# A change to a kernel

A Trainium2 kernel in raw Bass. Each change is traced through the code before it is run; then its result is given, and at the end why.

## The inputs

From the reference program:

~~~python
D_MODEL = 1024
BATCH = 1
SEQ = 512
DEPTH = 1
CHUNK = 64
SGU_BLOCK = 128
D_A = 1024
A_GROUPS = 8
A_GROUP_DIM = D_A // A_GROUPS
D_B = 1024
POOL_WINDOWS = (2, 4, 8, 16)
B_GROUPS = len(POOL_WINDOWS)
B_GROUP_DIM = D_B // B_GROUPS
D_C = 1024
CONV_WIDTH = 3
N_BRANCH = 3
SPLIT_SIZES = (D_A, D_A, D_A, D_B, D_B, D_C, D_C, D_C, D_C, N_BRANCH * D_MODEL)
N_IN = sum(SPLIT_SIZES)
SPLIT_OFFSETS = tuple(int(o) for o in np.cumsum(SPLIT_SIZES)[:-1])
RMS_EPS = 1e-6
LN_EPS = 1e-5
DEPTH_2 = 2
N_EVEN = (DEPTH_2 + 1) // 2
N_ODD = DEPTH_2 // 2
EPS = 1e-6
W_A = 1024
S5_GROUP = 16
S5_GROUPS = W_A // S5_GROUP
S5_STATE = 64
S5_DT_MIN = 1e-3
S5_DT_MAX = 1e-1
W_B = 1024
CONV_K = 31
EV_INNER = W_A + W_B
EV_IN = 2 * W_A + 3 * W_B
GLA_HEADS = 4
GLA_DV = 2048
GLA_DK = GLA_DV // 2
GLA_HK = GLA_DK // GLA_HEADS
GLA_HV = GLA_DV // GLA_HEADS
GLA_LOWRANK = 16
GLA_TAU = 16.0
GLA_CHUNK = 64
OD_IN = 2 * GLA_DK + 2 * GLA_DV + GLA_LOWRANK
_drawn_inputs = setup_inputs
def setup_inputs(seed=0):
    out = dict(first_inputs(seed))
    for name, value in second_inputs(seed + 1).items():
        if name != "x":
            out[name + "_2"] = value
    return out
def setup_inputs(seed=0):
    import zlib
    import numpy as np
    out = dict(_drawn_inputs(seed))
    spreads = {}
    factors = {'sgu_ln_g': 4.017,
     'sgu_ln_b': 8.0,
     'sgu_b': 3.22,
     'pool_b': 8.0,
     'conv_b': 8.0,
     's5_lambda_re_2': 200.0,
     's5_b_glu_2': 8.0,
     'conv_ln_b_2': 3.204,
     's5_lambda_im_2': 28.376,
     's5_log_dt_2': 30.528,
     's5_b_re_2': 38.88,
     's5_b_im_2': 39.656,
     's5_c_re_2': 39.024,
     's5_c_im_2': 38.84}
    for name, (base, spread) in spreads.items():
        noise = np.random.default_rng([zlib.crc32(name.encode()), seed]).standard_normal(out[name].shape)
        drawn = base * np.exp(spread * noise) if base else spread * noise
        out[name] = __import__('jax').numpy.asarray(drawn.astype(out[name].dtype))
    for name, factor in factors.items():
        out[name] = (out[name] * factor).astype(out[name].dtype)
    return out
~~~

## The kernel

This version passes the check below. Parts that the changes do not touch are left out, as marked.

~~~python
from contextlib import ExitStack
import numpy as np
import concourse.bass as bass
from concourse import mybir
F32 = mybir.dt.float32
F32R = mybir.dt.float32r
U32 = mybir.dt.uint32
ALU = mybir.AluOpType
ACT = mybir.ActivationFunctionType
P = 128
SEQ = 512
D = 1024
KT = D // P
TT = SEQ // P
NC = 512
RING = 4
# ... lines 17 to 32 left out
HK = 256
HV = 512
# ... lines 35 to 37 left out
LR_HALF = 64
# ... lines 39 to 45 left out
VEC = {n: i for i, n in enumerate(
# ... lines 47 to 125 left out
N_STATIC = _sum(1, len(JOBS))
# ... lines 127 to 142 left out
def loaded(h, at, last=False):
    before = 16 * transfers(N_STATIC - RING) + 32
    return h * 80 + before + {V_AT: 16, R_AT: 32, QK_AT: 48 if last else 64, QK_AT + 4: 80}[at]
W_IN = {n: i * D for i, n in enumerate(
    ["a_u", "a_v", "a_z", "b_p", "b_z", "c_h", "c_b", "c_c", "c_z", "g0", "g1", "g2"])}
EV_IN = {n: i * D for i, n in enumerate(["a_in", "a_z2", "b_val", "b_gate", "b_z2"])}
class Order:
    def __init__(self, eng, sem):
        self.eng, self.sem, self.n, self.base = eng, sem, 0, 0
# ... lines 152 to 155 left out
    def wait(self, n=None):
        self.eng.wait_ge(self.sem, self.base + (self.n if n is None else n))
def three_branch_s5_gla_kernel(nc, a, out):
    ctx = ExitStack()
    with ctx:
# ... lines 161 to 168 left out
        for name, size in (("WR", 16384), ("WH", 16384), ("WL", 16384), ("HH", 16384), ("HL", 16384),
# ... lines 170 to 177 left out
        WH = put("WH", "WH", [RING, 2, NC], F32R)
        WL = put("WL", "WL", [RING, 2, NC], F32R)
# ... lines 180 to 182 left out
        YL = put("YL", "YL", [KT, SEQ], F32R)
# ... lines 184 to 204 left out
        PRL = put("PRL", "WL", [P], skip=12288)
        PRS = put("PRS", "WL", [32], skip=12800)
# ... lines 207 to 225 left out
        STAT = put("STAT", "SMALL", [4, 4], skip=272)
        BNA = put("BNA", "SMALL", [4, 2], skip=336)
        EPS = put("EPS", "SMALL", [2], skip=368)
# ... lines 229 to 241 left out
        XST = put("XST", "SMALL", [10, TT])
# ... lines 243 to 256 left out
        S = put("S", "YH", [2, PAIRS, NCH])
        YT = put("YT", "R3", [T4, D])
        YO = put("YO", "R2", [TT, D])
        YO2 = put("YO2", "R2", [TT, D])
# ... lines 261 to 270 left out
        PROW1 = put("PROW1", "R4", [D])
        YG2 = put("YG2", "R5", [TT, D])
        JUNK2 = put("JUNK2", "YL", [2, NC])
# ... lines 274 to 293 left out
        PS = ctx.enter_context(nc.psum_tensor("PS", [P, 8, NC], F32))
# ... lines 295 to 301 left out
        w_hi, w_lo, weights_used = sem("w_hi"), sem("w_lo"), sem("weights_used")
# ... lines 303 to 339 left out
            "e_abs", "g_scan", "e_q", "e_ke", "e_d", "dec_in", "qd_done", "kx_done", "qx_done"))
        lr_out, g_out, sc_out, xs_out, o_out, sm_out = (sem(n) for n in (
            "lr_out", "g_out", "sc_out", "xs_out", "o_out", "sm_out"))
        on_done, ot_out = sem("on_done"), sem("ot_out")
        qk_copied, v_copied, r_copied = (sem(n) for n in (
            "qk_copied", "v_copied", "r_copied"))
        g_read, ats_copied, sq_sum, y2_add = (sem(n) for n in (
            "g_read", "ats_copied", "sq_sum", "y2_add"))
        o_sq, o_std, o_f, o_hi, o_lo, rr_in = (sem(n) for n in (
            "o_sq", "o_std", "o_f", "o_hi", "o_lo", "rr_in"))
        y2_zero = sem("y2_zero")
        ng_in = sem("ng_in")
        x_turned, lr_copied, grow_in = sem("x_turned"), sem("lr_copied"), sem("grow_in")
        v_lo, ats_hi, ats_lo, xs_hi, xs_lo = (sem(n) for n in ("v_lo", "ats_hi", "ats_lo", "xs_hi", "xs_lo"))
        sq5, std5, fin, fin_out, prow1_in = sem("sq5"), sem("std5"), sem("fin"), sem("fin_out"), sem("prow1_in")
        xg_half, x_sums, x_base, x_left, x_sum = (sem(n) for n in (
            "xg_half", "x_sums", "x_base", "x_left", "x_sum"))
        halves_done, y2_half, yg_done = sem("halves_done"), sem("y2_half"), sem("yg_done")
        def col(name, kt, n=1):
            c = 8 * VEC[name] + kt
            return PRM[:, c:c + n]
        def by_chunk(dram):
            return dram.rearrange("(c t) d -> c t d", t=T4)
        def chunked(v, back=False):
            if back:
                return v.rearrange("p (c t) -> p t c", t=T4)
            return v.rearrange("p (t c) -> p c t", t=T4)
        def tokens(dram):
            return dram.rearrange("(t p) d -> p t d", p=P)
        def correction(b, ri, q, slot):
            seg = S[:, :, FB * b:FB * b + FB, :].rearrange("p r g (s j) -> p r g s j", j=SEG_CH)
            shape = [P, FB, SEG - 1, SEG_CH - 1]
            return (FIX[:, slot], seg[:, ri, :, 1:SEG, 0:SEG_CH - 1],
                    TAB[:, q, FB * b:FB * b + FB, 0:SEG_CH - 1].unsqueeze(2).to_broadcast(shape),
                    seg[:, ri ^ q, :, 0:SEG - 1, SEG_CH - 1:SEG_CH].to_broadcast(shape),
                    ALU.subtract if (ri, q) == (0, 1) else ALU.add)
        x_d = tokens(a["x"][0])
        ctx.enter_context(nc.allow_non_contiguous_dma(reason="small S5 tables, loaded once"))
        block = ctx.enter_context(nc.Block())
        A, B = [PS[:, m, :] for m in range(4)], [PS[:, 4 + m, :] for m in range(4)]
# ... lines 380 to 385 stand in the diff
            return LWHL[:, :, :].rearrange("p k (m c) -> p k m c", m=2)[:, :, :, c0:c0 + LOWRANK]
        def pair_scores(i):
            return B[2 + i // 3][:, (i % 3) * P:(i % 3 + 1) * P]
        pair_groups = ((0, B[2][:, 0:3 * P], slice(1, 4)), (1, B[3][:, 0:2 * P], slice(5, 7)), (1, B[3][:, 2 * P:3 * P], slice(9, 10)))
        diagonal = slice(0, BLOCKS, 4)
        @block.sync
        def _(sp):
            def halves_out(dst, src, which):
                for g in range(2):
                    half = slice(64 * g, 64 * g + 64)
                    sp.dma_start(dst[half, :, half], src(half)).then_inc(which, 16)
            def chunk(n, src, first=False):
                slot = n % RING
                if summed(n - RING):
                    sp.wait_ge(w_neg, n - RING - SUM_FROM + 1)
                elif n >= RING:
                    sp.wait_ge(w_lo, n - RING + 1)
                if n in PAIRED:
                    for b in range(2):
                        sp.dma_start(WR[:, slot, :, 256 * b:256 * b + 256],
                                     src[:, D * b:D * b + 256].rearrange("(k p) n -> p k n", p=P)).then_inc(w_loaded[slot], 16)
                    return
                sp.dma_start(WR[:, slot, :, :], src.rearrange("(k p) n -> p k n", p=P)).then_inc(w_loaded[slot], 16)
            def c_tables():
                for i, name in enumerate(("s5_c_re_2", "s5_c_im_2", "s5_c_re_2")):
                    sp.dma_start(CRAW[:, :, i, :], a[name][0].rearrange("(t x) p n -> (x p) t n", x=8)).then_inc(c_in, 16)
            def unit(name, src, col0, cols=NC):
                for q in range(4):
                    chunk(chunks_before(name) + q, src[q * 2 * P:(q + 1) * 2 * P, col0:col0 + cols])
            def vg_unit(i):
                unit(f"b_vg.{i}", ev_in, EV_IN["b_val"] + 256 * i, D + 256)
            def section(name, src, col0, rows=D):
                n0 = chunks_before(name + ".0")
                per = rows // (2 * P)
                if summed(n0 + 4) or summed(n0 - 4):
                    for u in range(2):
                        for q in range(per):
                            chunk(n0 + u * per + q, src[q * 2 * P:(q + 1) * 2 * P, col0 + u * NC:col0 + (u + 1) * NC])
                    return
                with sp.Fori(0, 2) as u:
                    for q in range(per):
                        slot = q % RING
                        sp.wait_ge(w_lo, u * per + (n0 + q - RING + 1))
# ... lines 429 to 463 left out
            for m in (d_wt[:, 0], d_wt[:, 1], d_g[:, 0], d_g[:, 1], d_tm):
                for g in range(2):
                    rows, cols = slice(64 * g, 64 * g + 64), slice(64 - 64 * g, P - 64 * g)
                    sp.dma_start(m[rows, :, cols],
# ... lines 468 to 476 left out
            for ri in range(2):
                for b in range(2):
                    for g in range(2):
                        half = slice(64 * g, 64 * g + 64)
# ... lines 481 to 518 left out
            def tables_in(r0, n, v_in, t_in):
                rows = slice(r0, r0 + n)
# ... lines 521 to 550 left out
            def head_chunk(n, j, pieces):
                if summed(N_STATIC - 1) and n is N_STATIC and j < RING:
                    sp.wait_ge(w_neg, n + (j - RING + 1) - SUM_FROM)
                else:
                    sp.wait_ge(w_lo, n + (j - RING + 1))
# ... lines 556 to 563 left out
            def gu_rows(h):
                for m in range(2):
                    cols, r0 = bass.ds(h * HK + m * P, P), m * LR_HALF
                    for r in (r0, r0 + LR_LOW):
                        sp.dma_start(GU[r:r + LOWRANK, :], a["gla_w_gate_up_2"][0][:, cols]).then_inc(gu_in, 16)
                    sp.dma_start(GU[r0 + LR_ONES:r0 + LR_ONES + 1, :], a["gla_b_gate_2"][0:1, cols]).then_inc(gu_in, 16)
# ... lines 570 to 597 left out
            sp.dma_start(PROW1[:, :], a["norm_post_2"][1:2, :].broadcast_to([P, D])).then_inc(prow1_in, 16)
            for t in range(TT - 1):
                sp.wait_ge(fin, t + 1)
                sp.dma_start(tokens(out[0])[:, t, :], YO2[:, t, :]).then_inc(fin_out, 16)
            for u in range(2):
                sp.wait_ge(fin, TT + u)
                sp.dma_start(tokens(out[0])[:, TT - 1, u * NC:(u + 1) * NC], YO2[:, TT - 1, u * NC:(u + 1) * NC]).then_inc(fin_out, 16)
            sp.wait_ge(fin_out, 16 * (TT + 1))
        @block.gpsimd
        def _(pool):
# ... lines 608 to 613 left out
            pool.affine_select(out=ident[:, :], in_=ident[:, :], compare_op=ALU.not_equal, fill=1.0, base=0,
                               pattern=[[-1, P]], channel_multiplier=1).then_inc(consts, 1)
            seq.inc(pool.affine_select(out=MJ8[:, :, :], in_=MJ8[:, :, :], compare_op=ALU.is_ge, fill=0.0, base=0,
                                       pattern=[[-64, 2], [-16, 4]], channel_multiplier=1))
            seq.wait()
            seq.inc(pool.affine_select(out=MJ8[:, :, :], in_=MJ8[:, :, :], compare_op=ALU.is_ge, fill=0.0, base=15,
# ... lines 620 to 635 left out
            for i, name in enumerate(("s5_b_re_2", "s5_b_im_2")):
# ... lines 637 to 744 left out
            while n < SEG_CH:
# ... lines 746 to 748 left out
                for i, (y0, y1, op) in enumerate(((by[0], by[1], ALU.subtract), (by[1], by[0], ALU.add))):
# ... lines 750 to 762 left out
            def add_weights(job):
                name, u = job.split(".")
                for q in range(4):
                    n = chunks_before(job) + q
                    pool.wait_ge(w_neg, n - SUM_FROM + 1)
                    if n in PAIRED:
                        for b in range(2):
                            c0 = EV_IN["b_val"] + D * b + 256 * int(u)
                            pool.dma_start(WL[:, n % RING, :, 256 * b:256 * b + 256],
                                           ev_in[q * 2 * P:(q + 1) * 2 * P, c0:c0 + 256].rearrange("(k p) n -> p k n", p=P),
                                           accum_op=ALU.add).then_inc(w_summed[n % RING], 16)
                        continue
                    pool.dma_start(WL[:, n % RING, :, :],
# ... lines 776 to 790 left out
            seq.inc(pool.affine_select(out=CMASK[:, :], in_=CMASK[:, :], compare_op=ALU.is_ge, fill=0.0, base=0,
# ... lines 792 to 797 left out
            pool.memset(YO2[:, :, :], 0.0).then_inc(y2_zero, 1)
        @block.scalar
        def _(act):
# ... lines 801 to 806 left out
            def split(count=4):
                for n in range(state["chunk"], min(state["chunk"] + count, N_STATIC)):
# ... lines 809 to 811 left out
                    act.activation(WH[:, n % RING, :, :], WR[:, n % RING, :, :], ACT.Copy).then_inc(w_hi, 1)
                    if summed(n):
                        act.activation(WL[:, n % RING, :, :], WR[:, n % RING, :, :], ACT.Copy, scale=-1.0).then_inc(w_neg, 1)
                state["chunk"] = min(state["chunk"] + count, N_STATIC)
            def rms_tile(x, t, junk, sq, std):
                act.activation(junk, x, ACT.Square, accum_out=STAT[:, 0, t:t + 1]).then_inc(sq, 1)
                act.wait_ge(sq, t + 1)
                act.activation(STAT[:, 1, t:t + 1], STAT[:, 0, t:t + 1], ACT.Sqrt, scale=1.0 / D, bias=EPS[:, 0:1]).then_inc(std, 1)
            def load_sqrt(i=0):
                act.activation(BNA[:, i, 0:1], EPS[:, 0:1], ACT.Sqrt)
            def turned(job, kt0, vec):
                for m in range(4):
                    act.wait_ge(side_done, side_after(job, m + 1))
                    act.activation(HH[:, kt0 + m, :], bank(job, m), ACT.Copy, scale=col(vec, kt0 + m)).then_inc(h_hi, 1)
            def hsplit(n, j0, count, value):
                for j in range(j0, j0 + count):
                    act.wait_ge(w_loaded[j % RING], value)
                    act.wait_ge(weights_used, n + (j - RING + 1))
                    act.activation(WH[:, j % RING, :, :], WR[:, j % RING, :, :], ACT.Copy).then_inc(w_hi, 1)
            def evac(job, outs, func, waits=None, inc=banks_act, **kw):
                act.wait_ge(weights_used if job in UNITS else side_done,
                            used_after(job) if job in UNITS else side_after(job))
                for m, o in enumerate(outs):
# ... lines 835 to 881 left out
            for i, name in enumerate(("sgu_ln_g", "sgu_ln_b")):
# ... lines 883 to 895 left out
            for i, (lags, sign) in enumerate(((GRE, 1.0), (GNI, -1.0))):
                for m in range(2):
                    for g in range(2):
                        half = slice(64 * g, 64 * g + 64)
                        src = bank("c_t", 2 * (i ^ g) + m).rearrange("p (r g q) -> p r g q", g=2, q=S5_GROUP)
                        act.activation(lags[half, 16 * m:16 * m + 16, 0, :], src[half, :, g, :], ACT.Copy, scale=sign).then_inc(banks_act, 1)
# ... lines 902 to 907 left out
            act.activation(STAT[:, 2, :], BNA[:, :, 1], ACT.Sqrt, bias=EPS[:, 1:2]).then_inc(v_std, 1)
# ... lines 909 to 913 left out
            for i, n in enumerate((116, 128, 120)):
# ... lines 915 to 937 left out
            for i in range(2):
# ... lines 939 to 941 left out
                for m in range(4):
                    half, r0 = slice(64 * (m % 2), 64 * (m % 2) + 64), 8 * (m // 2)
# ... lines 944 to 1009 left out
            def square(x, junk, row, t, sums):
                act.activation(junk, x, ACT.Square, accum_out=XST[:, row, t:t + 1]).then_inc(sums, 1)
# ... lines 1012 to 1018 left out
            act.activation(XST[:, 2, :], XST[:, 0, :], ACT.Copy, scale=1.0 / D, bias=RMS_EPS).then_inc(x_base, 1)
            for t in range(TT):
# ... lines 1021 to 1026 left out
                act.activation(XST[:, 6, t:t + 1], XST[:, 4, t:t + 1], ACT.Identity, scale=RMS_EPS / D,
                               bias=XST[:, 3, t:t + 1]).then_inc(x_left, 1)
# ... lines 1029 to 1032 left out
                act.activation(XST[:, 7, t:t + 1], XST[:, 5, t:t + 1], ACT.Sqrt, scale=1.0 / D,
                               bias=XST[:, 6, t:t + 1]).then_inc(std2, 1)
                act.activation(XST[:, 8, t:t + 1], XST[:, 4, t:t + 1], ACT.Sqrt, scale=1.0 / D,
                               bias=XST[:, 2, t:t + 1]).then_inc(std1, 1)
# ... lines 1037 to 1104 left out
            via_tmp("glu.0", ACT.Sigmoid, GLUV, bias=lambda m: col("b_glu", m))
            ya_halves(range(4))
            split()
            via_tmp("glu.1", ACT.Sigmoid, GLUV, bias=lambda m: col("b_glu", 4 + m))
# ... lines 1109 to 1114 left out
            for kt in range(KT):
                act.wait_ge(z_cent, kt + 1)
                act.activation(SQ[:, kt, :], CP[:, kt, CPAD:], ACT.Square).then_inc(z_sq, 1)
# ... lines 1118 to 1120 left out
            act.activation(RS[:, :], bank("moments", 1), ACT.Sqrt, bias=EPS[:, 0:1]).then_inc(banks_act, 1)
            act.activation(BNA[:, 3, 0:1], EPS[:, 0:1], ACT.Silu)
            split(1)
            def z_silu(kts):
                for kt in kts:
                    act.wait_ge(z_norm, kt + 1)
                    act.activation(CP[:, kt, CPAD:], CP[:, kt, CPAD:], ACT.Silu, scale=col("ln_g2", kt),
                                   bias=col("ln_b2", kt)).then_inc(z_act, 1)
# ... lines 1129 to 1158 left out
            def values_out(t):
# ... lines 1160 to 1163 left out
                act.activation(V2[:, t, :], A[t], ACT.Copy).then_inc(v_copied, 1)
# ... lines 1165 to 1188 left out
            def head(h, last, first=False):
                n = head_base(h)
                seq.base, seq.n = h * HSEQ_ACT, 0
                if first:
# ... lines 1193 to 1197 left out
                    for r0 in (0, LR_HALF):
                        act.activation(LR[r0:r0 + LR_ONES, :], B[0][r0:r0 + LR_ONES, :], ACT.Copy).then_inc(lr_copied, 1)
# ... lines 1200 to 1202 left out
                for m in range(2):
                    seq.inc(act.activation(ET[:, m, :], B[m], ACT.Abs))
                for m in range(2):
                    seq.wait(m + 1)
                    seq.inc(act.activation(ET[:, m, :], ET[:, m, :], ACT.Exp, scale=-1.0))
                for m in range(2):
                    seq.wait(m + 3)
                    act.activation(ET[:, m, :], ET[:, m, :], ACT.Ln, bias=1.0).then_inc(e_abs, 1)
                act.wait_ge(g_scan, h * 2 + 1)
                act.activation(ET[:, :, :], BC[:, :, :], ACT.Exp, scale=1.0 / GLA_TAU).then_inc(e_q, 1)
                act.activation(DEC[:, :, :], BC[:, :, :].rearrange("p k (c t) -> p k c t", t=CHUNK)[:, :, :, CHUNK - 1],
                               ACT.Exp, scale=1.0 / GLA_TAU).then_inc(dec_in, 1)
                if first:
                    hsplit(n, R_AT, 3, loaded(h, R_AT))
                    qk_out(n + 4, A)
# ... lines 1218 to 1220 left out
                act.activation(ET[:, :, :], BC[:, :, :], ACT.Exp, scale=-1.0 / GLA_TAU).then_inc(e_ke, 1)
# ... lines 1222 to 1225 left out
                act.activation(ET[:, :, :], KX[:, :, :], ACT.Exp, scale=1.0 / GLA_TAU).then_inc(e_d, 1)
                hsplit(n, R_AT + 3, 1, loaded(h, R_AT))
                if not first:
                    act.wait_ge(weights_used, n + 4)
                    for m in range(4):
                        act.activation(V2[:, m, :], A[m], ACT.Copy).then_inc(v_copied, 1)
                seq.inc(act.activation(STAT[:, 2, 0:1], EPS[:, 0:1], ACT.Silu))
                hsplit(n, QK_AT, 3, loaded(h, QK_AT, last))
                act.wait_ge(weights_used, n + 8)
                for m in range(4):
                    act.activation(RR[:, m, :], B[m], ACT.Silu).then_inc(r_copied, 1)
                seq.wait(5)
                seq.inc(act.activation(STAT[:, 2, 0:1], EPS[:, 0:1], ACT.Sqrt))
# ... lines 1239 to 1242 left out
                    act.activation(SH[:, blocks, :].rearrange("p s i -> p (s i)"), scores, ACT.Copy).then_inc(xs_hi, 1)
                hsplit(n, QK_AT + 3, 1, loaded(h, QK_AT, last))
                def square(m):
                    act.wait_ge(o_f, h * 4 + (m + 1))
                    act.activation(junk[m], A[m], ACT.Square).then_inc(o_sq, 1)
                def out_hi(m):
                    act.wait_ge(o_f, h * 4 + (m + 1))
                    act.activation(OH[:, m, :], RR[:, m, :], ACT.Copy).then_inc(o_hi, 1)
                def out_std(sums):
                    act.wait_ge(sm_out, h + 1)
                    act.activation(STAT[:, 1, :], sums[:, 0:8 * TT].rearrange("p (t c) -> p t c", c=8)[:, :, 0], ACT.Sqrt,
                                   scale=1.0 / HV, bias=EPS[:, 0:1]).then_inc(o_std, 1)
                if last:
                    def norm(t):
                        act.wait_ge(o_out, h * 4 + (t + 1))
                        act.activation(junk[t], A[t], ACT.Square, accum_out=STAT[:, 0, t:t + 1]).then_inc(o_sq, 1)
                        act.wait_ge(o_sq, h * 4 + (t + 1))
                        act.activation(STAT[:, 1, t:t + 1], STAT[:, 0, t:t + 1], ACT.Sqrt, scale=1.0 / HV,
                                       bias=EPS[:, 0:1]).then_inc(o_std, 1)
                    def tile_hi(t):
                        act.wait_ge(o_f, h * 4 + (t + 1))
                        act.activation(tile_of(OH3, t), tile_of(RR, t), ACT.Copy).then_inc(o_hi, 1)
                    norm(0)
                    norm(1)
                    tile_hi(0)
                    norm(2)
                    norm(3)
                    for t in range(1, TT):
                        tile_hi(t)
                    return
                for m in range(4):
                    square(m)
                for m in range(4):
                    out_hi(m)
                hsplit(n, out_at(last), 2, loaded(h, out_at(last)))
                out_std(A[0])
                if not last:
                    qk_out(n + 12, B)
                    hsplit(n, out_at(last) + 2, 2, loaded(h, out_at(last)))
            head(0, False, True)
# ... lines 1283 to 1299 stand in the diff
            state = {"chunk": 0, "via": 0}
            def split(count=4):
                for n in range(state["chunk"], min(state["chunk"] + count, N_STATIC)):
                    if summed(n):
                        continue
                    s = n % RING
                    dve.wait_ge(w_hi, n + 1)
                    dve.tensor_tensor(WL[:, s, :, :], WR[:, s, :, :], WH[:, s, :, :].bitcast(F32),
                                      ALU.subtract).then_inc(w_lo, SUM_TO - SUM_FROM + 1 if n == SUM_TO else 1)
                state["chunk"] = min(state["chunk"] + count, N_STATIC)
            def done(job):
                dve.wait_ge(weights_used if job in UNITS else side_done,
                            used_after(job) if job in UNITS else side_after(job))
            def tile_done(job, t, n0):
                if t < TT - 1:
                    dve.wait_ge(tiles_done, n0 + t + 1)
                else:
                    dve.wait_ge(weights_used, used_after(job))
            def rstd_tile(t):
                seq.inc(dve.reciprocal(STAT[:, 3, t:t + 1], STAT[:, 1, t:t + 1]))
                seq.wait()
            def turned(job, kt0, vec, version):
                for m in range(4):
                    kt = kt0 + m
                    dve.wait_ge(h_hi, 8 * version + kt + 1)
                    dve.scalar_tensor_tensor(HL[:, kt, :], bank(job, m), col(vec, kt), HH[:, kt, :].bitcast(F32),
                                             ALU.mult, ALU.subtract).then_inc(h_lo, 1)
            def hsplit(n, j0, count):
                for j in range(j0, j0 + count):
                    s = j % RING
                    dve.wait_ge(w_hi, n + (j + 1))
                    dve.tensor_tensor(WL[:, s, :, :], WR[:, s, :, :], WH[:, s, :, :].bitcast(F32),
                                      ALU.subtract).then_inc(w_lo, 1)
            def y_low(version, src, kts):
                for kt in kts:
                    dve.wait_ge(y_hi, 8 * version + kt + 1)
                    dve.tensor_tensor(YL[:, kt, :], src(kt), YH[:, kt, :].bitcast(F32), ALU.subtract).then_inc(y_lo, 1)
            def h_low(version, src, kts):
                for kt in kts:
                    dve.wait_ge(h_hi, 8 * version + kt + 1)
# ... lines 1340 to 1345 left out
            def times_tmp(dsts, src=TMP):
                for i, (job, m, d) in enumerate(dsts):
# ... lines 1348 to 1352 left out
            def norm_x0(t):
                dve.wait_ge(std0, t + 1)
                rstd_tile(t)
                dve.scalar_tensor_tensor(XN0[:, t, :], X[:, t, :], STAT[:, 3, t:t + 1], NGROW[:, :], ALU.mult, ALU.mult).then_inc(xn0, 1)
# ... lines 1357 to 1387 left out
            seq.inc(dve.reciprocal(STAT[:, 3, :], STAT[:, 2, :]))
            seq.wait()
            dve.wait_ge(ln_in, 32)
            n = [seq.inc(dve.tensor_scalar(V[:, t, :], V[:, t, :], BNA[:, t, 0:1], STAT[:, 3, t:t + 1],
# ... lines 1392 to 1795 left out
            def out_norm(t):
                dve.wait_ge(std3, t + 1)
                rstd_tile(t)
                seq.inc(dve.scalar_tensor_tensor(YO[:, t, :], YO[:, t, :], STAT[:, 3, t:t + 1], PROW0[:, :], ALU.mult, ALU.mult))
# ... lines 1800 to 1802 left out
            def x2_norm(t):
                dve.wait_ge(std4, t + 1)
                rstd_tile(t)
                dve.scalar_tensor_tensor(XN2[:, t, :], X1[:, t, :], STAT[:, 3, t:t + 1], GROW[:, :], ALU.mult, ALU.mult).then_inc(xn2, 1)
# ... lines 1807 to 1809 left out
            def values_lo(t):
                dve.wait_ge(v_copied, t + 1)
                dve.tensor_tensor(V2L[:, t, :], A[t], V2[:, t, :].bitcast(F32), ALU.subtract).then_inc(v_lo, 1)
# ... lines 1813 to 1847 left out
            def head(h, last, first=False):
                n = head_base(h)
                seq.base, seq.n = h * HSEQ_DVE + seq0, 0
# ... lines 1851 to 1853 left out
                for m in range(2):
                    dve.wait_ge(e_abs, h * 2 + (m + 1))
                    dve.scalar_tensor_tensor(ET[:, m, :], B[m], 0.0, ET[:, m, :], ALU.min, ALU.subtract).then_inc(g_read, 1)
# ... lines 1857 to 1896 left out
                for m in range(0 if first else 4):
                    dve.wait_ge(v_copied, h * 4 + (m + 1))
                    dve.tensor_tensor(V2L[:, m, :], A[m], V2[:, m, :].bitcast(F32), ALU.subtract).then_inc(v_lo, 1)
# ... lines 1900 to 1905 left out
                for c in range(2):
                    half = slice(64 * c, 64 * c + CHUNK)
                    dve.copy_predicated(ATS[half, :, half], CMASK[half, half].bitcast(U32).unsqueeze(1).to_broadcast([CHUNK, TT, CHUNK]),
                                        A[2][half, 0:TT * CHUNK].rearrange("p (t i) -> p t i", i=CHUNK)).then_inc(ats_copied, 1)
                dve.wait_ge(ats_copied, h * 3 + 2)
                dve.tensor_copy(ATS[0:CHUNK, :, CHUNK:P],
                                A[3][0:CHUNK, 0:TT * CHUNK].rearrange("p (t i) -> p t i", i=CHUNK)).then_inc(ats_copied, 1)
                dve.wait_ge(ats_hi, h + 1)
                dve.tensor_tensor(SL[:, diagonal, :], ATS[:, :, :], SH[:, diagonal, :].bitcast(F32), ALU.subtract).then_inc(ats_lo, 1)
                for i, (group, scores, blocks) in enumerate(pair_groups):
# ... lines 1916 to 1920 left out
                if last:
                    def norm(t):
                        dve.wait_ge(o_std, h + t + 1)
                        seq.inc(dve.reciprocal(STAT[:, 3, t:t + 1], STAT[:, 1, t:t + 1]))
                        seq.wait()
                        dve.tensor_scalar(ON[:, t, :], A[t], STAT[:, 3, t:t + 1], None, ALU.mult).then_inc(on_done, 1)
                    def gated_tile(t):
                        dve.wait_ge(ot_out, t + 1)
                        dve.tensor_tensor(tile_of(RR, t), A[t].rearrange("p (m i) -> p m i", i=P), tile_of(RR, t), ALU.mult).then_inc(o_f, 1)
# ... lines 1930 to 1950 left out
                def gated(m):
                    dve.wait_ge(o_out, h * 4 + (m + 1))
                    dve.tensor_tensor(RR[:, m, :], A[m], RR[:, m, :], ALU.mult).then_inc(o_f, 1)
                def out_lo(m):
                    dve.wait_ge(o_hi, h * 4 + (m + 1))
                    dve.tensor_tensor(OL[:, m, :], RR[:, m, :], OH[:, m, :].bitcast(F32), ALU.subtract).then_inc(o_lo, 1)
                def add_squares(m):
                    dve.wait_ge(o_sq, h * 4 + (m + 2))
                    return seq.inc(dve.tensor_tensor(junk[m], junk[m], junk[m + 1], ALU.add))
                def sum_squares():
                    seq.wait(add_squares(2))
                    dve.tensor_tensor(junk[0], junk[0], junk[2], ALU.add).then_inc(sq_sum, 1)
                def out_rstd():
                    dve.wait_ge(o_std, h + 1)
                    seq.inc(dve.reciprocal(STAT[:, 3, :], STAT[:, 1, :]))
                    seq.wait()
                dve.wait_ge(rr_in, h * 4 + 4)
                gated(0)
                gated(1)
                add_squares(0)
                gated(2)
                gated(3)
                sum_squares()
                for m in range(4):
                    out_lo(m)
                hsplit(n, out_at(last), 2)
                out_rstd()
                hsplit(n, out_at(last) + 2, 2)
                dve.wait_ge(y2_zero, 1)
                dve.wait_ge(y2_add, h * 8 + 8)
                for u in range(2):
                    if u:
                        hsplit(n, HEAD_CHUNKS + V_AT, 2)
                    dve.wait_ge(weights_used, n + (out_at(last) + 2 * (u + 1)))
                    for t in range(TT):
                        dve.scalar_tensor_tensor(YO2[:, t, u * NC:(u + 1) * NC], (A, B)[u][t], STAT[:, 3, t:t + 1],
                                                 YO2[:, t, u * NC:(u + 1) * NC], ALU.mult, ALU.add).then_inc(y2_add, 1)
                assert seq.n == HSEQ_DVE
            head(0, False, True)
            with dve.Fori(1, HEADS - 1) as h:
# ... lines 1991 to 2019 stand in the diff
            state = {"n": 0}
            def free(name):
                i = NAMES.index(name)
                if i < 2:
                    return
                prev = JOBS[i - 2]
                if _sum(3, i - 1):
                    pe.wait_ge(banks_act, _sum(3, i - 1))
                if _sum(4, i - 1):
                    pe.wait_ge(banks_dve, _sum(4, i - 1))
                if prev[5]:
                    pe.wait_ge(h_lo if prev[5][0] == "h" else y_lo, prev[5][1])
            def free_bank(name, m):
                i = NAMES.index(name)
                if i < 2:
                    return
                a, d, lo = JOBS[i - 2][3:]
                if lo:
                    pe.wait_ge(h_lo, lo[1] - 3 + m)
                elif (a, d) == (4, 0):
                    pe.wait_ge(banks_act, _sum(3, i - 2) + m + 1)
                elif (a, d) == (0, 4):
                    pe.wait_ge(banks_dve, _sum(4, i - 2) + m + 1)
                elif m == 0:
                    free(name)
            halves = ((0, 0), (0, 1), (1, 0))
            nowait = lambda kt: None
            def low_ready(n):
                if summed(n):
                    pe.wait_ge(w_summed[n % RING], 16 * transfers(n, SUM_FROM))
                else:
                    pe.wait_ge(w_lo, n + 1)
            def unit(n0, out_banks, acts, kt_ready, rows, tok=None, slot0=0, per=4, chunks=None, bank_ready=None,
                     by_tile=False, before_tile=None, kks=(0, 1)):
                if by_tile:
                    for m in range(4):
                        if before_tile:
                            before_tile(m)
                        for q in range(4):
                            if m == 0:
                                low_ready(n0 + q)
                            for kk in range(2):
# ... lines 2062 to 2064 left out
                                for i, (wi, ai) in enumerate(halves):
                                    mm = pe.matmul(out_banks[m], tok(acts(kt)[ai], m), (WH, WL)[wi][:, q, kk, :],
# ... lines 2067 to 2069 left out
                            elif q == 3:
                                mm.then_inc(tiles_done, 1)
                    return
                for q in chunks or range(per):
                    s = (slot0 + q) % RING
                    low_ready(n0 + q)
                    for kk in kks:
                        kt = 2 * q + kk
                        kt_ready(kt)
                        for m in range(4):
                            if bank_ready and kt == 0:
                                bank_ready(m)
                            for i, (wi, ai) in enumerate(halves):
                                w, x = (WH, WL)[wi], acts(kt)[ai]
# ... lines 2084 to 2090 left out
            def tile(x, m):
                return x[:, m * P:(m + 1) * P]
# ... lines 2093 to 2099 left out
            def section(name, acts, r, rows=False, tok=tile, per=4, units=(0, 1), by_tile=False):
                for u in units:
# ... lines 2102 to 2104 left out
                    unit(chunks_before(job), [bank(job, m) for m in range(4)], acts, r if u == 0 else (lambda kt: None),
                         rows, tok, per=per, by_tile=by_tile and u == 1,
                         bank_ready=None if by_tile else (lambda m: free_bank(job, m)))
            def turn(job, srcs, done):
                for m, four in enumerate(srcs):
                    free_bank(job, m)
                    for t, (src, wait) in enumerate(four):
# ... lines 2112 to 2115 left out
            def turn_tokens(job, x, s, tok=tile):
# ... lines 2117 to 2119 left out
                def part(i, t):
# ... lines 2121 to 2127 left out
                for i in range(2):
                    free(f"{job}.{i}")
                    for t in range(TT - 1):
                        part(i, t)
                identity_turns(11)
                for i in range(2):
                    part(i, TT - 1)
# ... lines 2135 to 2141 left out
            def first_product(t, q):
# ... lines 2143 to 2146 left out
                for kk in range(2):
                    for i, (wi, ai) in enumerate(halves):
                        mm = pe.matmul(bank("a_v.0", t), tile(H(2 * q + kk)[ai], t), (WH, WL)[wi][:, q, kk, :],
# ... lines 2150 to 2192 left out
            for i, n in enumerate((116, P, 8 * CONV_K - P)):
# ... lines 2194 to 2221 left out
            for i in range(2):
                for oc in range(2):
                    for g in range(2):
                        free_bank(f"k.{i}", 2 * oc + g)
                    for r in range(8):
                        pr = 8 * (2 * i + oc) + r
                        for ri, lags in enumerate((GRE, GNI)):
                            for g in range(2):
                                half = slice(64 * g, 64 * g + 64)
# ... lines 2231 to 2238 left out
            for i in range(2):
                pe.wait_ge(pw_lo, i + 1)
                free(f"pool.{i}")
                for m in range(4):
# ... lines 2243 to 2245 left out
                    for k in range(2):
                        for j, (wi, ai) in enumerate(halves):
                            mm = pe.matmul(bank(f"pool.{i}", m), (PWH, PWL)[wi][:, g, k, (kt % 2) * P:(kt % 2 + 1) * P],
                                           Y(2 * g + k)[ai], start=(k == 0 and j == 0), stop=(k == 1 and j == 2))
# ... lines 2250 to 2312 left out
            ev_a(0, (0, 1, 2, 3))
            pe.wait_ge(ones_in, 1)
            ev_a(1, (0,))
            free("moments")
            pe.wait_ge(summed_up, 1)
            pe.matmul(bank("moments", 0), ONES[:, :], MU[:, :], start=True, stop=True).then_inc(side_done, 1)
            ev_a(1, (1,))
            for k in range(KT // 2):
                if k == 2:
                    ev_a(1, (2,), (0,))
                pe.wait_ge(summed_up, 2 + k)
                mm = pe.matmul(bank("moments", 1), ONES[:, :], SQ[:, 2 * k, :], start=(k == 0), stop=(k == KT // 2 - 1))
            mm.then_inc(side_done, 1)
            ev_a(1, (2,), (1,))
            ev_a(1, (3,))
            section("pw", Y, ready(y_lo, 5))
            section("ev_b", H, ready(h_lo, 4), rows=True, by_tile=True, units=(0,))
            def turn_x2(t):
                if t < 2:
                    pe.wait_ge(banks_dve, dve_after("ev_b.0"))
                else:
                    pe.wait_ge(h_lo, 40 + t - 1)
                pe.wait_ge(xn2, t + 1)
                for kt in range(KT):
                    mm = pe.transpose(turned_x2(t)[:, kt, :], XN2[:, t, kt * P:(kt + 1) * P], ident[:, :])
                mm.then_inc(x_turned, 1)
            def first_values(t):
                if t:
                    if t < TT - 1:
                        turn_x2(t + 1)
                pe.wait_ge(banks_dve, dve_after("ev_b.1", t + 1))
                pe.wait_ge(h_lo, 40 + t + 1)
            free("ev_b.1")
            unit(chunks_before("ev_b.1"), [bank("ev_b.1", m) for m in range(4)], H, nowait, True, tile, by_tile=True,
                 before_tile=lambda m: turn_x2(0) if m == TT - 1 else None)
            turn_x2(1)
            unit(N_STATIC, A, H, nowait, True, tile, by_tile=True, before_tile=first_values)
            pe.wait_ge(lw_lo, 1)
            for kt in range(KT):
                for i, x in enumerate(H(kt)):
# ... lines 2353 to 2365 stand in the diff
                    unit(n + V_AT, A, H, nowait, False, chunks=(0,), bank_ready=lambda m: pe.wait_ge(v_lo, m + 1))
                    pe.wait_ge(lr_copied, 2)
                else:
                    unit(n + V_AT, A, H, nowait, True, tile, chunks=(0,), bank_ready=lambda m: pe.wait_ge(y2_add, h * 8 + (m + 1)))
                    pe.wait_ge(y2_add, h * 8 + 6)
                    pe.wait_ge(qk_copied, h * 4 + 2)
                pe.wait_ge(gu_in, h * 96 + 96)
                for m in range(2):
                    rows = slice(m * LR_HALF, (m + 1) * LR_HALF)
                    mm = pe.matmul(B[m], GU[rows, :], LR[rows, :], start=True, stop=True)
                mm.then_inc(g_out, 1)
                if first:
                    unit(n + V_AT, A, H, nowait, False, chunks=(1, 2, 3))
                else:
                    unit(n + V_AT, A, H, nowait, True, tile, chunks=(1, 2, 3))
                    pe.wait_ge(qk_copied, h * 4 + 4)
                    pe.wait_ge(y2_add, h * 8 + 8)
                pe.wait_ge(g_read, h * 2 + 2)
                unit(n + R_AT, B, H, nowait, False)
                pe.wait_ge(v_lo, h * 4 + 4)
                if first:
                    pe.wait_ge(qk_copied, 4)
                pe.wait_ge(kx_done, h + 1)
                pe.wait_ge(qx_done, h + 1)
                for t in range(TT):
                    for k in range(2):
                        for c in range(2):
                            half, now = slice(64 * c, 64 * c + CHUNK), slice(t * P + 64 * c, t * P + 64 * c + CHUNK)
                            pe.matmul(A[2][half, t * CHUNK:(t + 1) * CHUNK], KE[:, k, now], QD[:, k, now],
                                      start=(k == 0), stop=(k == 1))
                for t in range(TT):
                    for k in range(2):
                        mm = pe.matmul(A[3][0:CHUNK, t * CHUNK:(t + 1) * CHUNK], KD1[:, k, t, :],
                                       QD[:, k, t * P + CHUNK:(t + 1) * P], start=(k == 0), stop=(k == 1))
                mm.then_inc(sc_out, 1)
                def attend(m):
                    for s in range(TT):
                        for i, (wi, ai) in enumerate(halves):
                            scores = (SH, SL)[ai][:, 4 * s:3 * s + TT, :].rearrange("p b i -> p (b i)")
                            mm = pe.matmul(A[m][:, s * P:SEQ], (V2, V2L)[wi][:, s, m * P:(m + 1) * P], scores,
                                           start=(s == 0 and i == 0), stop=(s == TT - 1 and i == 2), skip_group_check=True)
                    mm.then_inc(o_out, 1)
                def product(out, weights, moving, start, stop):
                    for i, (wi, ai) in enumerate(halves):
                        mm = pe.matmul(out, weights[wi], moving[ai], start=start and i == 0, stop=stop and i == 2,
                                       skip_group_check=True)
                    return mm
                def attend_tile(t):
                    for s in (t, *range(t)):
                        b = 3 * s + t
                        mm = product(A[t], (SH[:, b, :], SL[:, b, :]), (V2[:, s, :], V2L[:, s, :]), s == t, s == max(t - 1, 0))
# ... lines 2417 to 2422 left out
                for i, (s, t) in enumerate(TILE_PAIRS):
# ... lines 2424 to 2431 left out
                if last:
                    O = acts_of(OH3, OL3)
                    def turn_out(t):
                        pe.wait_ge(on_done, t + 1)
                        for m in range(4):
                            mm = pe.transpose(A[t][:, m * P:(m + 1) * P], ON[:, t, m * P:(m + 1) * P], ident[:, :])
# ... lines 2438 to 2454 left out
                unit(n + QK_AT, B, H, nowait, False, chunks=(0,),
# ... lines 2456 to 2460 left out
                unit(n + QK_AT, B, H, nowait, False, chunks=(1, 2))
                pe.wait_ge(o_f, h * 4 + 1)
                square_sums(A[0])
                unit(n + QK_AT, B, H, nowait, False, chunks=(3,))
# ... lines 2465 to 2467 left out
                unit(n + out_at(last), A, O, o_ready, True, tile, slot0=0, per=2,
                     bank_ready=lambda m: pe.wait_ge(o_f, h * 4 + (m + 1)) if m else pe.wait_ge(o_std, h + 1))
                unit(n + (out_at(last) + 2), B, O, nowait, True, tile, slot0=2, per=2, bank_ready=free_b)
# ... lines 2471 to 2489 left out
~~~

## The check

Each version is built for the chip and then run in the instruction-level simulator with its race detector on. The run must end, and the outputs must be finite and agree with the reference within bounds. A version can fail by a data race, a semaphore race, a deadlock, NaN or inf, wrong values, a read of memory that it has not written, or a refusal by the build. The simulator fills memory that was never written with NaN and refuses most reads of bytes that still belong to an earlier tile.

## Change 1, to the kernel above

~~~diff
--- before.py
+++ after.py
@@ -380,6 +380,8 @@
         def turned_x2(t, first=4):
             b = first + 2 * (t % 2)
             return PS[:, b:b + 2, :].rearrange("p b (k n) -> p (b k) n", n=P)
+        def last_parts(t):
+            return [slice(0, NC), slice(NC, D)] if t < TT - 1 else [slice(0, NC), slice(NC, NC + 256), slice(NC + 256, D)]
         def tile_of(x, t):
             return x[:, :, t * P:(t + 1) * P]
         def lw_part(c0):
@@ -1283,17 +1285,30 @@
             with act.Fori(1, HEADS - 1) as h:
                 head(h, False)
             head(HEADS - 1, True)
+            squared, halves_seen = 0, 0
             for t in range(TT):
-                for u in range(2):
-                    act.wait_ge(y2_half, 2 * t + u + 1)
-                    act.activation(JUNK2[:, u, :], YO2[:, t, u * NC:(u + 1) * NC], ACT.Square,
-                                   accum_out=STAT[:, 2 * u, t:t + 1]).then_inc(sq5, 1)
-                    if u == 0:
-                        act.wait_ge(sq5, 3 * t + 1)
+                parts = last_parts(t)
+                for i, cols in enumerate(parts):
+                    halves_seen += 1
+                    act.wait_ge(y2_half, halves_seen)
+                    if i == 2:
+                        act.wait_ge(sq5, squared)
+                    sums, base = (0, 1) if i == 0 else (2, 0)
+                    act.activation(JUNK2[:, :, :].rearrange("p u n -> p (u n)")[:, cols], YO2[:, t, cols], ACT.Square,
+                                   accum_out=STAT[:, sums, t:t + 1]).then_inc(sq5, 1)
+                    squared += 1
+                    act.wait_ge(sq5, squared)
+                    if i == 0:
                         act.activation(STAT[:, 1, t:t + 1], STAT[:, 0, t:t + 1], ACT.Copy, scale=1.0 / D, bias=RMS_EPS).then_inc(sq5, 1)
-                act.wait_ge(sq5, 3 * t + 3)
+                        squared += 1
+                    elif i < len(parts) - 1:
+                        act.activation(STAT[:, 0, t:t + 1], STAT[:, 2, t:t + 1], ACT.Identity, scale=1.0 / D,
+                                       bias=STAT[:, 1, t:t + 1]).then_inc(sq5, 1)
+                        squared += 1
+                act.wait_ge(sq5, squared)
+                before = 1 if len(parts) == 2 else 0
                 act.activation(STAT[:, 0, t:t + 1], STAT[:, 2, t:t + 1], ACT.Sqrt, scale=1.0 / D,
-                               bias=STAT[:, 1, t:t + 1]).then_inc(std5, 1)
+                               bias=STAT[:, before, t:t + 1]).then_inc(std5, 1)
         @block.vector
         def _(dve):
             seq = Order(dve, dve_seq)
@@ -1991,29 +2006,28 @@
                 head(h, False)
             head(HEADS - 1, True)
             seq.base, seq.n = 0, seq.base + seq.n
-            def last_add(t, u):
-                dve.wait_ge(halves_done, 2 * t + u + 1)
-                dve.tensor_tensor(YO2[:, t, u * NC:(u + 1) * NC], (B, A)[u][t], YO2[:, t, u * NC:(u + 1) * NC],
-                                  ALU.add).then_inc(y2_half, 1)
-            def weigh(t, u):
-                dve.wait_ge(y2_half, 2 * t + u + 1)
-                dve.tensor_tensor(YG2[:, t, u * NC:(u + 1) * NC], YO2[:, t, u * NC:(u + 1) * NC], PROW1[:, u * NC:(u + 1) * NC],
-                                  ALU.mult).then_inc(yg_done, 1)
+            def last_add(t, i, cols):
+                dve.wait_ge(halves_done, 2 * t + i + 1)
+                u = cols.start // NC
+                bank_cols = slice(cols.start - u * NC, cols.stop - u * NC)
+                dve.tensor_tensor(YO2[:, t, cols], (B, A)[u][t if i < 2 else 0][:, bank_cols], YO2[:, t, cols], ALU.add).then_inc(y2_half, 1)
+            def weigh(t, i, cols):
+                dve.wait_ge(y2_half, 2 * t + i + 1)
+                dve.tensor_tensor(YG2[:, t, cols], YO2[:, t, cols], PROW1[:, cols], ALU.mult).then_inc(yg_done, 1)
             def last_norm(t):
                 dve.wait_ge(std5, t + 1)
                 seq.inc(dve.reciprocal(STAT[:, 3, t:t + 1], STAT[:, 0, t:t + 1]))
                 seq.wait()
-                dve.wait_ge(yg_done, 2 * t + 2)
+                dve.wait_ge(yg_done, 2 * t + len(last_parts(t)))
                 for cols in ([slice(0, D)] if t < TT - 1 else [slice(0, NC), slice(NC, D)]):
                     dve.scalar_tensor_tensor(YO2[:, t, cols], YG2[:, t, cols], STAT[:, 3, t:t + 1], X1[:, t, cols],
                                              ALU.mult, ALU.add).then_inc(fin, 1)
             for t in range(TT):
-                last_add(t, 0)
                 if t == 0:
                     dve.wait_ge(prow1_in, 16)
-                weigh(t, 0)
-                last_add(t, 1)
-                weigh(t, 1)
+                for i, cols in enumerate(last_parts(t)):
+                    last_add(t, i, cols)
+                    weigh(t, i, cols)
                 last_norm(t)
         @block.tensor
         def _(pe):
@@ -2353,13 +2367,20 @@
                     mm = pe.matmul(B[0], LWHL[:, kt, :], x, start=(kt == 0 and i == 0), stop=(kt == KT - 1 and i == 1))
             mm.then_inc(lr_out, 1)
             def out_tile(n0, acts, t, u):
-                for kt in range(4):
-                    if t == 0 and kt % 2 == 0:
-                        pe.wait_ge(w_lo, n0 + (2 * u + kt // 2 + 1))
-                    for i, (wi, ai) in enumerate(halves):
-                        mm = pe.matmul((B, A)[u][t], tile(acts(kt)[ai], t), (WH, WL)[wi][:, 2 * u + kt // 2, kt % 2, :],
-                                       start=(kt == 0 and i == 0), stop=(kt == 3 and i == 2))
-                mm.then_inc(halves_done, 1)
+                for part, cols in enumerate(last_parts(t)):
+                    if cols.start // NC != u:
+                        continue
+                    out_bank = (B, A)[u][t if part < 2 else 0]
+                    if part == 2:
+                        pe.wait_ge(y2_half, 2)
+                    cols = slice(cols.start - u * NC, cols.stop - u * NC)
+                    for kt in range(4):
+                        if t == 0 and kt % 2 == 0:
+                            pe.wait_ge(w_lo, n0 + (2 * u + kt // 2 + 1))
+                        for i, (wi, ai) in enumerate(halves):
+                            mm = pe.matmul(out_bank[:, cols], tile(acts(kt)[ai], t), (WH, WL)[wi][:, 2 * u + kt // 2, kt % 2, cols],
+                                           start=(kt == 0 and i == 0), stop=(kt == 3 and i == 2))
+                    mm.then_inc(halves_done, 1)
             def head(h, last, first=False):
                 n = head_base(h)
                 if first:
~~~

### Trace

1. Hunks in order.
   - New helper `last_parts(t)`: two column ranges of 512 for t = 0..2, and 0:512, 512:768, 768:1024 for t = 3.
   - ACT tail: running counts `squared` and `halves_seen`, squares by part into `JUNK2`, sums in `STAT` rows 0, 1 and 2, semaphores `y2_half`, `sq5`, `std5`.
   - DVE tail: `last_add` and `weigh` take column ranges. They touch `YO2`, `YG2`, `PROW1`, banks A and B, and `halves_done`, `y2_half`, `yg_done`. The `prow1_in` wait moves ahead of `last_add(0, 0)`.
   - PE `out_tile`: one accumulation group per part. The third part of tile 3 goes to bank `A[0]` behind `pe.wait_ge(y2_half, 2)`.

2. Scope and names. `last_parts` stands with `turned_x2` and `tile_of`, outside the engine bodies and ahead of them, so all three engines see it. `NC` is 512 and `D` is 1024. `halves` in `out_tile` is the PE tuple from the same body. Every name is bound.

3. PE, tile 0. For u = 0, part 0 has start 0, so `0 // 512 = 0` matches; the bank is `B[0]` with cols 0:512. Part 1 has start 512 and is skipped. For u = 1, part 1 matches, the bank is `A[0]`, and local cols are 0:512. The `w_lo` waits at kt 0 and 2 are still inside the kt loop. Each call increments `halves_done` once, as before. Tiles 1 and 2 behave the same, giving six increments after tile 2.

4. PE, tile 3. For u = 0, part 0 goes to `B[3]`, count 7. For u = 1, part 1 (512:768) goes to `A[3]`, local 0:256, count 8. Part 2 has start 768, `768 // 512 = 1`, bank `A[0]`, local 256:512, count 9. The weight slice is `[:, 2 * u + kt // 2, kt % 2, 256:512]`, 256 columns, matching the 256 output columns. The stationary operand is still a 128-column tile. Each output lies inside one 2 KiB bank and starts at a 1024-byte offset or 0.

5. Do the counts rely on the order of the `out_tile` calls? The calls are left out. The old DVE wait `2 * t + u + 1` had tile t half u as increment number 2t+u+1, and the diff changes no call. The tile 3 waits become 7, 8 and 9, which match step 4 under that order.

6. Is `A[0]` free when part 2 writes it? Its last printed content is tile 0, half 1. Its reader is `last_add(0, 1, ...)`, which takes `(B, A)[1][0]` and then increments `y2_half`. That is the second increment: `last_add(0, 0)` is first, and `weigh(0, 0)` between them waits for `y2_half` at 1. VectorE's queue is strict FIFO by the Trainium skill's PSUM page, and the increment comes on the producing instruction. The PE wait for 2 therefore means that the read of `A[0]` has finished.

7. Can that PE wait hang? It needs `halves_done` 1 and 2, produced by tile 0 earlier in the same PE stream, plus `prow1_in`, because the DVE waits for it first. Nothing in tile 0 depends on tile 3. The wait at 2 is reachable once `prow1_in` is.

8. The moved `prow1_in` wait. Previously `last_add(0, 0)` ran before it; now it runs after. Could the DMA into `PROW1` itself wait for `y2_half`? The lines just before `sp.dma_start(PROW1[:, :], ...)` are left out. The printed DMA carries no such wait, and the printed later waits are on `fin` and `fin_out`. No printed line makes a cycle, and the point remains a small unseen risk.

9. Bank conflicts at tile 3. The Trainium skill's PSUM page reports an error when TensorE writes a bank and quadrant while another engine reads it. While part 1 fills `A[3]`, the DVE may read `B[3]`. While part 2 fills `A[0]`, the DVE may read `A[3]`. These are separate banks. Putting part 2 in `A[3]` would have collided; the expression `t if part < 2 else 0` avoids it. ACT reads only `YO2` and `STAT` in this tail.

10. Accumulation flags. Part 2 starts with `start=(kt == 0 and i == 0)` in `A[0]`, whose earlier group has stopped. Clearing that bank's bits loses nothing, since it clears bits and not data, and the earlier group has stopped. Part 1 in `A[3]` is a separate bank, and no two groups are open together in one bank. The DVE reads exactly 0:256 of `A[3]` and 256:512 of `A[0]`: for i = 2, `bank_cols` is `768-512 : 1024-512`, bank index 0. Producer and consumer agree.

11. DVE trips. For t = 0: `y2_half` 1 and 2, `yg_done` 1 and 2, and `last_norm` waits for 2. For t = 2: 5 and 6, waiting for 6. For t = 3: `last_add` makes 7, 8, 9; `weigh` waits for 7, 8, 9; `yg_done` ends at 9 and `last_norm` waits for 6 + 3 = 9. The three ranges cover 0:1024 without overlap, so `YG2[:, 3, :]` is whole. `fin` still rises to 3 and then 5, as sync expects.

12. ACT, t = 0. `halves_seen` 1: square into row 0, `sq5` 1, wait 1, Copy to row 1, `sq5` 2. Then `halves_seen` 2: square into row 2, `sq5` 3, wait 3. With two parts, `1 < 1` is false, so no Identity runs. Sqrt uses row 2 with bias row 1. The wait at 3 also covers the Copy, since ACT is FIFO. After t = 2, `squared` is 9.

13. ACT, t = 3. Row 0 square gives 10, Copy to row 1 gives 11. Part 1 waits `y2_half` 8, writes row 2 for 12, and waits 12. Identity computes row 2 / D + row 1 into row 0, giving 13; the earlier Copy that read row 0 is already complete. Part 2 waits `y2_half` 9, then `sq5` 13, so the Identity's read of row 2 is over before the new accumulator output replaces it. That gives 14, and it waits 14. Sqrt reads row 2 and bias row 0 and writes row 0.

14. Is that Sqrt hazardous, with output and bias the same [P,1] element? One element per partition is computed as func(scale·in + bias), so the value has to be read before the result exists. Row 0 was written by the Identity, complete at 13. The value is sqrt((s0+s1+s2)/D + eps), with eps added once, in the Copy. `last_norm` takes the reciprocal of row 0, as before.

15. `JUNK2` view. `rearrange("p u n -> p (u n)")` on a [P, 2, 512] tensor gives 1024 contiguous columns, and the parts fall in separate ranges. The next tile rewrites 0:512 only after the wait at the end of the tile. `YO2` is overwritten by `last_norm` only after `std5`, which follows all the squares. Identity with a [P,1] bias already occurs in this kernel in the `XST` code.

16. Weighing. The riskiest new access is the write of `A[0]` columns 256:512 while tile 0's half may still be in use; `pe.wait_ge(y2_half, 2)` closes it. The second is the reuse of `STAT` rows 0 and 2 in tile 3, closed by `act.wait_ge(sq5, squared)`. The residue is the hidden lines before the `PROW1` load. The forecast is that the version passes.

Verdict before the run: it passes the check (chance of passing: 90 in 100).

### Result

The version passed the check. It also gave the right result on a Trainium2 chip.

## Why change 1 passed

A near version failed with a data race:

~~~text
PsumBankConflict: PSUM bank conflict (core 0): DVE READ(PS) and the earlier PE WRITE(PS) both use PSUM bank 3, partitions 0-31, and nothing orders them: the earlier instruction is PE instruction #7382 and engine DVE is only synchronized with PE instructions through #7370.
Prior Instruction I-13883 :  PE Matmult out=[dt.float32@PS_set+1792:[[4096, 128], [1, 256]]] in=[dt.float32r@WL_51_set+3840:[[4096, 128], [1, 256]], dt.float32r@OH3_160_set+1920:[[2048, 128], [1, 128]]] start_tensor_calc=False stop_tensor_calc=True tile_size=(128, 128) tile_position=(0, 0)  update:S[halves_done]++1
[cut]
~~~

From that version to this one:

~~~diff
--- before.py
+++ after.py
@@ -2011,5 +2011,5 @@
                 u = cols.start // NC
                 bank_cols = slice(cols.start - u * NC, cols.stop - u * NC)
-                dve.tensor_tensor(YO2[:, t, cols], (B, A)[u][t][:, bank_cols], YO2[:, t, cols], ALU.add).then_inc(y2_half, 1)
+                dve.tensor_tensor(YO2[:, t, cols], (B, A)[u][t if i < 2 else 0][:, bank_cols], YO2[:, t, cols], ALU.add).then_inc(y2_half, 1)
             def weigh(t, i, cols):
                 dve.wait_ge(y2_half, 2 * t + i + 1)
@@ -2368,7 +2368,10 @@
             mm.then_inc(lr_out, 1)
             def out_tile(n0, acts, t, u):
-                for cols in last_parts(t):
+                for part, cols in enumerate(last_parts(t)):
                     if cols.start // NC != u:
                         continue
+                    out_bank = (B, A)[u][t if part < 2 else 0]
+                    if part == 2:
+                        pe.wait_ge(y2_half, 2)
                     cols = slice(cols.start - u * NC, cols.stop - u * NC)
                     for kt in range(4):
@@ -2376,5 +2379,5 @@
                             pe.wait_ge(w_lo, n0 + (2 * u + kt // 2 + 1))
                         for i, (wi, ai) in enumerate(halves):
-                            mm = pe.matmul((B, A)[u][t][:, cols], tile(acts(kt)[ai], t), (WH, WL)[wi][:, 2 * u + kt // 2, kt % 2, cols],
+                            mm = pe.matmul(out_bank[:, cols], tile(acts(kt)[ai], t), (WH, WL)[wi][:, 2 * u + kt // 2, kt % 2, cols],
                                            start=(kt == 0 and i == 0), stop=(kt == 3 and i == 2))
                     mm.then_inc(halves_done, 1)
~~~

The easiest place to break is tile 3's half 1, which is now computed as two accumulation groups. `halves_done` 8 releases the DVE to read columns 0:256 of `A[3]` while the PE is already issuing the third part.

In the near version that part used `(B, A)[u][t][:, cols]`, which is again `A[3]`, columns 256:512. The message shows exactly this write: `PS_set+1792` is 3 * 512 + 256, so bank 3, 256 columns wide, with `update:S[halves_done]++1`. The DVE read is not printed. It is likely the `last_add` of the second part. The columns are disjoint, but the rule, given by the message and by the Trainium skill's PSUM page, goes by bank and quadrant.

Here `out_bank = (B, A)[u][t if part < 2 else 0]` moves the third part to `A[0]`, and the DVE line picks the same bank with `t if i < 2 else 0`. `A[0]` still held tile 0's half 1, so `pe.wait_ge(y2_half, 2)` holds the PE until the second `last_add` has read it. That read needs nothing that tile 3's `out_tile` produces, so the wait closes no cycle in the printed lines.

The trace in hindsight. The forecast was right. Step 9 decided it: it separates `A[3]` from `A[0]` and states that part 2 in `A[3]` "would have collided", which the near version's run confirms. Step 6 closes the reuse of `A[0]`. The recounts hold: `halves_done` 7, 8, 9; `yg_done` 9; `sq5` 9 after tile 2, then 10 to 14. 

Step 5 rested on the left-out `out_tile` calls, and step 8 on the left-out lines before the `PROW1` load; the pass settles both for this kernel in the simulator. Step 14 inferred from the formula that the Sqrt may write its own bias element; the simulator and the chip both gave right results.

To carry over. When one PSUM tile's matmul is split so that a reader can start on the first part, check that the later part, unless it waits for that reader, writes a different bank or quadrant, not merely other columns, and that a wait covers the last reader of the bank it borrows.
